# A change to a kernel

A Trainium2 kernel in raw Bass. Each change is traced through the code before it is run; then its result is given, and at the end why.

## The inputs

From the reference program:

~~~python
D_MODEL = 1024
BATCH = 1
SEQ = 512
DEPTH = 2
MEM_LEN = 256
DA_HEADS = 8
DA_HEAD_DIM = 64
DA_V_DIM = 2 * DA_HEAD_DIM
DA_WIDTH = DA_HEADS * DA_V_DIM
QK_WIDTH = DA_HEADS * 2 * DA_HEAD_DIM
LAMBDA_INIT_SCALE = 0.1
CONV_WIDTH = 512
CONV_K = 3
MEM_HEADS = 4
MEM_HEAD_DIM = 128
MEM_WIDTH = MEM_HEADS * MEM_HEAD_DIM
N_BRANCH = 3
ROPE_THETA = 10000.0
Q_BLOCK = 128
N_EXPERTS = 16
N_GROUPS = 4
EXPERTS_PER_GROUP = N_EXPERTS // N_GROUPS
TOP_K = 2
D_FF_EXPERT = 512
EXPERT_BLOCK = 128
LN_EPS = 1e-5
RMS_EPS = 1e-5
DEEPNORM_ALPHA = (2 * DEPTH) ** 0.25
DEEPNORM_BETA = (8 * DEPTH) ** -0.25
IN_SIZES = (QK_WIDTH, QK_WIDTH, DA_WIDTH, CONV_WIDTH, CONV_WIDTH, CONV_WIDTH, MEM_WIDTH, N_BRANCH * D_MODEL)
IN_COLS = sum(IN_SIZES)
IN_SPLITS = tuple(sum(IN_SIZES[:i + 1]) for i in range(len(IN_SIZES) - 1))
DEPTH_2 = 1
RWKV_WIDTH = D_MODEL // 2
RWKV_HEAD = 64
RWKV_HEADS = RWKV_WIDTH // RWKV_HEAD
DECAY_RANK = 64
AAA_RANK = 64
GATE_RANK = 128
LNX_EPS = 64e-5
def setup_inputs(seed=0):
    out = dict(first_inputs(seed))
    for name, value in second_inputs(seed + 1).items():
        if name != "x":
            out[name + "_2"] = value
    return out
def setup_inputs(seed=0):
    import zlib
    import numpy as np
    out = dict(_drawn_inputs(seed))
    spreads = {}
    factors = {'lambda_q1': 5.809,
     'lambda_q2': 4.24,
     'lambda_k2': 4.194,
     'diff_subln_g': 8.0,
     'router_bias': 6.678,
     'b_gate_2': 8.0,
     'rwkv_w2_2': 8.0,
     'rwkv_lnx_b_2': 4.518,
     's5_a_re_2': 200.0,
     's5_b_glu_2': 8.0,
     'ffn_conv_b_2': 3.472,
     's5_a_im_2': 34.576,
     's5_b_re_2': 47.888,
     's5_b_im_2': 47.624,
     's5_c_re_2': 47.864,
     's5_c_im_2': 48.096,
     's5_log_step_2': 37.2}
    for name, (base, spread) in spreads.items():
        noise = np.random.default_rng([zlib.crc32(name.encode()), seed]).standard_normal(out[name].shape)
        drawn = base * np.exp(spread * noise) if base else spread * noise
        out[name] = __import__('jax').numpy.asarray(drawn.astype(out[name].dtype))
    for name, factor in factors.items():
        out[name] = (out[name] * factor).astype(out[name].dtype)
    return out
~~~

## The kernel

This version passes the check below. Parts that the changes do not touch are left out, as marked.

~~~python
from contextlib import ExitStack, nullcontext
import math
import numpy as np
import concourse.bass as bass
from concourse import mybir
F32 = mybir.dt.float32
I32 = mybir.dt.int32
ALU = mybir.AluOpType
ACT = mybir.ActivationFunctionType
AX = mybir.AxisListType.X
P = 128
SEQ = 512
D = 1024
KT = D // P
TT = SEQ // P
# ... lines 16 to 21 left out
E_N = 16
# ... lines 23 to 26 left out
RING = 4
# ... lines 28 to 30 left out
D_FF = 2816
FF_T = D_FF // P
# ... lines 33 to 73 left out
        self.at, n = {}, 0
# ... lines 75 to 77 left out
        self.total = n
# ... lines 79 to 82 left out
PARAM_WIDTHS += [("router_bias", E_N), ("norm_mix_pre", KT), ("norm_mix_post", KT), ("norm_ffn_pre", KT),
                 ("norm_ffn_post", KT), ("b_gate", 16), ("shift_mu", 14), ("w0", CT), ("a0", CT), ("k_k", CT),
                 ("k_a", CT), ("r_k", CT), ("lnx_w", CT), ("lnx_b", CT), ("s5_re", 16), ("s5_im", 16),
                 ("s5_step", 16), ("s5_d", CT), ("b_glu", CT), ("ffn_conv_w", 3 * 2 * FF_T),
                 ("ffn_conv_b", 2 * FF_T)]
PARAMS = Columns(PARAM_WIDTHS)
# ... lines 89 to 101 left out
def expert_chunks(l):
    names = []
    for n in range(N_BLOCKS):
        names += [("gate", l, n), ("up", l, n)]
        if n:
            names.append(("down", l, n - 1))
    return names + [("down", l, N_BLOCKS - 1)]
S5_STREAM = [("s5_work", 0, 0), ("s5_mats", 0, 0)] + [("s5_tables", 0, _c) for _c in range(4)]
KEPT_SLOTS, KEPT_UNTIL = S5_STREAM[:2], ("in2", 0, 5)
# ... lines 111 to 124 stand in the diff
        out += layer_chunks(l) + expert_chunks(l)
    return out + SECOND
def place_stream(names):
    slot, earlier, filled, kept = [], [], [], set()
    last, total, turn = [None] * RING, [0] * RING, 0
    for i, n in enumerate(names):
        if n == KEPT_UNTIL:
            kept = set()
        while turn in kept:
# ... lines 134 to 140 stand in the diff
            kept.add(turn)
        turn = (turn + 1) % RING
    return slot, earlier, filled
class Banks:
    def __init__(self, ps, full, free):
        self.ps, self.full, self.free = ps, full, free
        self.uses, self.of, self.turn = [0] * 8, {}, 0
    def plan(self, key, bank=None):
        if bank is None:
            bank, self.turn = self.turn, (self.turn + 1) % 8
        self.of[key] = (bank, self.uses[bank])
        self.uses[bank] += 1
    def bank(self, key):
        return self.ps[self.of[key][0]]
    def vacant(self, key):
        b, n = self.of[key]
        return self.free[b], n
    def full_sem(self, key):
        return self.full[self.of[key][0]]
    def made(self, key):
        b, n = self.of[key]
        return self.full[b], n + 1
    def free_sem(self, key):
        return self.free[self.of[key][0]]
    def read_done(self, key):
        b, n = self.of[key]
        return self.free[b], n + 1
class Tally:
    def __init__(self, sem):
        self.sem, self.base, self.made = sem, 0, 0
    def up(self):
        self.made += 1
        return self.sem
    def at(self, n):
        return self.sem, self.base + n
    def last(self):
        return self.sem, self.made
class Machine:
    def __init__(self, nc, ctx, dram):
# ... lines 180 to 189 left out
        self.B = [sb(f"B{i}", [P, KT, SEQ]) for i in range(6)]
        self.tmp = sb("tmp", [P, 4, SEQ])
# ... lines 192 to 208 left out
        self.index = {n: i for i, n in enumerate(self.stream)}
        self.slot_at, self.earlier, self.filled = place_stream(self.stream)
        self.issued = 0
        self.last_uses = {}
# ... lines 213 to 217 left out
    def c(self, name):
        return self.const[:, CONST_NAMES.index(name), :]
    def p(self, name, i=None):
        a, b = PARAMS.at[name]
        return self.par[:, a:b] if i is None else self.par[:, a + i:a + i + 1]
    def tally(self, name):
        if name not in self.tallies:
            self.tallies[name] = Tally(self.sem(name))
        return self.tallies[name]
    def landed(self, name):
        i = self.index[name]
# ... lines 229 to 234 stand in the diff
    def issue_weights(self, block):
        @block.sync
        def _(sp):
            static = {n: i for i, n in enumerate(static_names())}
            while self.issued < len(self.stream):
                i = self.issued
                name = self.stream[i]
                kind, l, n = name
                if i == 1:
                    sp.wait_ge(self.ring_full[0], 16)
                    sp.wait_ge(self.x_loaded, 16)
                    for dst, src in ((self.const[:, :, :], self.dram["consts"]), (self.par[:, :], self.dram["params"]),
                                     (self.rt[:, 3 * P:4 * P], self.dram["consts"][:, CONST_NAMES.index("causal"), :])):
                        sp.dma_start(dst, src).then_inc(self.loaded, 16)
                        self.load_n += 16
                if kind in EXPERT_PART and n >= E_N and l not in self.routed:
                    break
                if self.earlier[i] is not None:
                    if self.earlier[i] not in self.last_uses:
                        break
                    sp.wait_ge(*self.last_uses[self.earlier[i]])
                slot, full = self.ring[self.slot_at[i]], self.ring_full[self.slot_at[i]]
                if kind in EXPERT_PART and n < E_N:
                    src = self.dram["w_expert"][(l * E_N + n) * 3 + EXPERT_PART[kind], :, :]
                    sp.dma_start(slot[:, :], src).then_inc(full, 16)
                elif kind in EXPERT_PART:
# ... lines 261 to 263 left out
                    at = e * 3 + (l * E_N * 3 + EXPERT_PART[kind])
                    src = self.dram["w_expert"][bass.ds(at, 1), :, :].rearrange("n p c -> p (n c)")
                    sp.dma_start(slot[:, :], src, cond=used, bounds_check="skip_entire_dma").then_inc(full, 16)
                elif kind == "s5_mats":
                    sp.wait_ge(self.matrix_stored, 16)
                    sp.dma_start(slot[:, 0:1024].rearrange("p (a b c) -> p a b c", a=2, c=P), self.dram["s5_b"]).then_inc(full, 16)
                    sp.dma_start(slot[:, 1024:2560], self.dram["s5_scaled_c"]).then_inc(full, 16)
                elif kind == "s5_tables":
# ... lines 272 to 278 stand in the diff
    def stage(self):
        for s in self.tallies.values():
            s.base = s.made
        return self.nc.Block()
def load_inputs(m):
    d = m.dram
    with m.stage() as block:
        @block.scalar
        def _(act):
            for dst, src in ((m.B[4][:, 0, :].bitcast(I32), d["positions"]), (m.small[:, :], d["small"])):
                act.dma_start(dst, src).then_inc(m.table_inputs, 16)
            act.dma_start(m.XT[:, :, :], d["xT"]).then_inc(m.x_loaded, 16)
            act.dma_start(m.B[4][:, 1, :], d["lambdas"]).then_inc(m.lambdas_loaded, 16)
            act.wait_ge(m.table_inputs, 2 * 16)
        @block.vector
        def _(dve):
            dve.memset(m.B[5][:, 0:2, :], 0.0)
            dve.memset(m.rt[:, 0:3 * P], 0.0)
        m.issue_weights(block)
def angle_tables(m):
# ... lines 299 to 301 left out
        def _(dve):
            pos = m.B[4][:, 0, :].bitcast(I32)
            dve.tensor_copy(ang[:, :], pos).then_inc(m.tally("dve_step").up(), 1)
            dve.wait_ge(*m.tally("dve_step").last())
            dve.tensor_scalar(ang[:, :], ang[:, :], m.small[:, INV_FREQ], None, ALU.mult).then_inc(m.tally("dve_step").up(), 1)
            dve.wait_ge(*m.tally("dve_step").last())
            reduce_angle(m, dve, ang, k)
    with m.stage() as block:
        @block.sync
        def _(sp):
            for dst, src in ((m.memT[:, :, :], m.dram["memT"]), (m.wr[:, :, :], m.dram["w_router"])):
                sp.dma_start(dst, src).then_inc(m.memory_loaded, 16)
        @block.scalar
        def _(act):
            act.activation(m.sin[:, :], ang[:, :], ACT.Sin)
            act.activation(half[:, :], ang[:, :], ACT.Sin, scale=0.5).then_inc(m.tally("half_sine").up(), 1)
        @block.vector
        def _(dve):
            dve.wait_ge(*m.tally("half_sine").at(1))
            dve.tensor_tensor(half[:, :], half[:, :], half[:, :], ALU.mult).then_inc(m.tally("dve_step").up(), 1)
            dve.wait_ge(*m.tally("dve_step").last())
            dve.tensor_scalar(m.cos[:, :], half[:, :], -2.0, 1.0, ALU.mult, ALU.add)
def reduce_angle(m, dve, ang, k):
    dve.tensor_scalar(k[:, :], ang[:, :], 1.0 / (2.0 * math.pi), MAGIC, ALU.mult, ALU.add).then_inc(m.tally("dve_step").up(), 1)
    dve.wait_ge(*m.tally("dve_step").last())
    dve.tensor_scalar(k[:, :], k[:, :], -MAGIC, None, ALU.add).then_inc(m.tally("dve_step").up(), 1)
    dve.wait_ge(*m.tally("dve_step").last())
    for part in (TWO_PI_1, TWO_PI_2, TWO_PI_3):
        dve.scalar_tensor_tensor(ang[:, :], k[:, :], -part, ang[:, :], ALU.mult, ALU.add).then_inc(m.tally("dve_step").up(), 1)
        dve.wait_ge(*m.tally("dve_step").last())
    dve.tensor_scalar(ang[:, :], ang[:, :], 3.1415925, -3.1415925, ALU.min, ALU.max).then_inc(m.tally("dve_step").up(), 1)
    dve.wait_ge(*m.tally("dve_step").last())
def project(m, pe, key, w, col, kts=KT, rhs=None):
    rhs = rhs or (lambda k: m.XT[:, k, :])
    pe.wait_ge(*m.banks.vacant(key))
    bank = m.banks.bank(key)
    for k in range(kts):
        ins = pe.matmul(bank[:, :], w(k, col), rhs(k), start=k == 0, stop=k == kts - 1)
    ins.then_inc(m.banks.full_sem(key), 1)
def by512(slot):
    v = slot[:, :].rearrange("p (k n) -> p k n", k=8)
    return lambda k, c: v[:, k, c * P:(c + 1) * P]
# ... lines 344 to 346 left out
def qkv(m, l):
    bk = m.banks
    raw = [m.B[3], m.B[4]]
    out = [m.B[0], m.B[1]]
    tiles = [(w, j) for w in range(2) for j in range(KT)]
    with m.stage() as block:
# ... lines 353 to 361 left out
        def _(pe):
# ... lines 363 to 370 left out
            for i, (w, j) in enumerate(tiles):
                name = ("in", l, i // 4)
                pe.wait_ge(*m.landed(name))
# ... lines 374 to 379 left out
            for n in range(8):
                half, t = n // 4, n % 4
                name = ("in", l, 4 + half)
                pe.wait_ge(*m.landed(name))
# ... lines 384 to 394 left out
        def _(act):
            for w, j in tiles:
                act.wait_ge(*bk.made(("qk", l, w, j)))
                bank = bk.bank(("qk", l, w, j))
                act.activation(raw[w][:, j, :], bank[:, :], ACT.Copy).then_inc(m.tally("raw_tile").up(), 1)
            for n in range(8):
                half, t = n // 4, n % 4
                act.wait_ge(*bk.made(("v", l, n)))
                bank = bk.bank(("v", l, n))
                act.activation(m.B[2][:, 2 * t + half, :], bank[:, :], ACT.Copy).then_inc(bk.free_sem(("v", l, n)), 1)
        @block.vector
        def _(dve):
            for i, (w, j) in enumerate(tiles):
# ... lines 408 to 411 left out
                tmp = m.T[i % 2]
                dve.tensor_tensor(tmp[:, :], bank[:, :], m.sin[:, :], ALU.mult).then_inc(m.tally("dve_step").up(), 1)
                dve.wait_ge(*m.tally("dve_step").last())
                dve.tensor_tensor(out[w][:, j, :], out[w][:, j, :], tmp[:, :], ALU.add).then_inc(bk.free_sem(("rot", l, w, j)), 1)
                dve.wait_ge(*bk.read_done(("rot", l, w, j)))
        m.issue_weights(block)
def lam_vectors(m):
    lb = m.B[4][:, 1, :].rearrange("p (n d) -> p n d", d=64)
    dots, exps = m.v[:, 2:6], m.v[:, 50:54]
    with m.stage() as block:
        @block.vector
        def _(dve):
            dve.wait_ge(m.lambdas_loaded, 16)
            dve.tensor_tensor(m.T[0][:, 0:256].rearrange("p (n d) -> p n d", d=64), lb[:, 0:8:2, :], lb[:, 1:8:2, :], ALU.mult).then_inc(m.tally("dve_step").up(), 1)
# ... lines 426 to 430 left out
            for l in range(DEPTH):
                lam_init = 0.8 - 0.6 * math.exp(-0.3 * l)
                dve.tensor_tensor(m.v[:, 6:7], exps[:, 2 * l + 1:2 * l + 2], exps[:, 2 * l:2 * l + 1], ALU.subtract).then_inc(m.tally("dve_step").up(), 1)
                dve.wait_ge(*m.tally("dve_step").last())
                dve.tensor_scalar(m.v[:, 47 + 2 * l:48 + 2 * l], m.v[:, 6:7], -lam_init, None, ALU.add).then_inc(m.tally("dve_step").up(), 1)
                dve.wait_ge(*m.tally("dve_step").last())
        @block.scalar
        def _(act):
            act.wait_ge(*m.tally("lambda_dots").at(1))
            act.activation(exps, dots, ACT.Exp).then_inc(m.tally("lambda_exps").up(), 1)
def softmax_attention(m, l, kind, n_heads, comps, keys_of, score, values, out, scale, buf, mask, clear=False):
    bk = m.banks
# ... lines 443 to 446 left out
    with m.stage() as block:
# ... lines 448 to 492 left out
            def _(pool):
                for n in range(N_BLOCKS):
                    pool.dma_start(m.dram["slots_x"][n * P:(n + 1) * P, :], m.B[5][:, 0:2, :]).then_inc(m.pool_dma, 16)
                    m.pool_n += 16
                pool.wait_ge(m.pool_dma, m.pool_n)
# ... lines 498 to 503 left out
        def finish(act, h):
            act.wait_ge(*bk.made(key("pv", h)))
            bank = bk.bank(key("pv", h))
            act.activation(out[:, h, :], bank[:, :], ACT.Copy).then_inc(bk.free_sem(key("pv", h)), 1)
# ... lines 508 to 542 left out
                    dve.tensor_tensor(v[:, 24:26], v[:, 20 + s:22 + s], v[:, 46 + 2 * l:48 + 2 * l], ALU.mult).then_inc(m.tally("dve_step").up(), 1)
                    dve.wait_ge(*m.tally("dve_step").last())
                    dve.tensor_scalar(m.T[0][:, 0:nk], prob[i % 2][1][:, 0:nk], v[:, 25:26], None, ALU.mult).then_inc(m.tally("dve_step").up(), 1)
# ... lines 546 to 553 left out
        def _(act):
            for i in range(n_u + 2):
                if i < n_u:
# ... lines 557 to 570 left out
                    act.activation(v[:, 30:31], v[:, 16 + s:17 + s], ACT.Copy).then_inc(m.tally("probs").up(), 1)
                if i >= 2:
# ... lines 573 to 579 left out
                    act.activation(mixT[u % 2][:, 0:nk], bank[:, 0:nk], ACT.Copy).then_inc(bk.free_sem(key("T", u)), 1)
# ... lines 581 to 584 left out
def attention(m, l):
    q, k, v = m.B[0], m.B[1], m.B[2]
    tmp = m.B[4]
# ... lines 588 to 596 left out
def conv_and_memory_inputs(m, l):
    bk = m.banks
# ... lines 599 to 603 left out
    with m.stage() as block:
# ... lines 605 to 611 left out
        def _(pe):
            for j in range(16):
                name = ("in", l, 6 + j // 4)
                pe.wait_ge(*m.landed(name))
# ... lines 616 to 625 left out
            pe.wait_ge(*m.landed(("mem_kv", l, 0)))
# ... lines 627 to 666 left out
            dve.tensor_scalar(m.v[:, 32:33], m.p(f"subln{l}"), 1.0 - lam_init, None, ALU.mult).then_inc(m.tally("dve_step").up(), 1)
# ... lines 668 to 678 left out
                dve.tensor_tensor(att[:, h, :], att[:, h, :], sq[:, h, :], ALU.mult).then_inc(m.tally("dve_step").up(), 1)
# ... lines 680 to 684 left out
                dve.tensor_tensor(zt, m.B[0][:, 4 + j, :], m.B[1][:, j, :], ALU.mult).then_inc(m.tally("dve_step").up(), 1)
                dve.wait_ge(*m.tally("dve_step").last())
                dve.tensor_scalar(y, zt, w(2), None, ALU.mult).then_inc(m.tally("dve_step").up(), 1)
                dve.wait_ge(*m.tally("dve_step").last())
                dve.scalar_tensor_tensor(y[:, 1:SEQ], zt[:, 0:SEQ - 1], w(1), y[:, 1:SEQ], ALU.mult, ALU.add).then_inc(m.tally("dve_step").up(), 1)
                dve.wait_ge(*m.tally("dve_step").last())
                dve.scalar_tensor_tensor(y[:, 2:SEQ], zt[:, 0:SEQ - 2], w(0), y[:, 2:SEQ], ALU.mult, ALU.add).then_inc(m.tally("dve_step").up(), 1)
                dve.wait_ge(*m.tally("dve_step").last())
                dve.tensor_tensor(y, y, m.B[0][:, j, :], ALU.mult).then_inc(m.tally("dve_step").up(), 1)
                dve.wait_ge(*m.tally("dve_step").last())
        m.issue_weights(block)
def memory_attention(m, l):
    tmp = m.B[4]
# ... lines 698 to 708 left out
        self.col = [V[:, 16 * i:16 * i + 16] for i in range(15)]
# ... lines 710 to 830 left out
    bk = m.banks
# ... lines 832 to 867 left out
                act.activation(sig[:, i % 4, :], bank[:, :], ACT.Sigmoid).then_inc(bk.free_sem(("gate", l, b, j)), 1)
# ... lines 869 to 894 left out
                dve.tensor_tensor(merged[:, j, :], merged[:, j, :], t, ALU.add).then_inc(m.tally("dve_step").up(), 1)
# ... lines 896 to 911 left out
    bk = m.banks
# ... lines 913 to 916 left out
        def _(pe):
            for j in range(KT):
                name = ("out", l, j // 4)
                pe.wait_ge(*m.landed(name))
                project(m, pe, ("mix", l, j), by512(m.slot_of(name)), j % 4, KT, lambda k: m.B[0][:, k, :])
                if j % 4 == 3:
                    m.last_use(name, ("mix", l, j))
        @block.vector
        def _(dve):
            for j in range(KT):
                dve.wait_ge(*bk.made(("mix", l, j)))
                bank = bk.bank(("mix", l, j))
                dve.scalar_tensor_tensor(m.B[1][:, j, :], m.XT[:, j, :], ALPHA, bank[:, :], ALU.mult, ALU.add).then_inc(bk.free_sem(("mix", l, j)), 1)
        m.issue_weights(block)
def layer_norm(m, l, which):
    bk = m.banks
# ... lines 933 to 968 left out
        def _(act):
            for k in range(KT):
                act.wait_ge(*m.tally("deviations").at(k + 1))
                act.activation(sq[:, k, :], t[:, k, :], ACT.Square).then_inc(m.tally("squares").up(), 1)
            act.wait_ge(*bk.read_done(("var", l, which)))
            act.activation(m.T[0][:, :], m.T[0][:, :], ACT.Sqrt).then_inc(m.tally("roots").up(), 1)
            for k in range(KT):
                act.wait_ge(*m.tally("normalised").at(k + 1))
                act.activation(m.XT[:, k, :], t[:, k, :], ACT.Identity, bias=m.p(b, k), scale=m.p(g, k))
        m.issue_weights(block)
def route(m, l):
    bk = m.banks
    R = m.B[5]
    at = [0]
# ... lines 983 to 991 left out
    logit, score, masked, tmp = area(TT, E_N), area(TT, E_N), area(TT, E_N), area(TT, E_N)
    first, second, both, rank = area(TT, E_N), area(TT, E_N), area(TT, E_N), area(TT, E_N)
# ... lines 994 to 1024 left out
        def _(act):
            act.wait_ge(*m.tally("shifted_logits").at(1))
            act.activation(score, logit, ACT.Exp).then_inc(m.tally("probs").up(), 1)
            for i in range(8):
                t, half = i // 2, i % 2
                act.wait_ge(*bk.made(("xtok", l, i)))
                bank = bk.bank(("xtok", l, i))
                act.activation(xtok[:, t, half * 512:(half + 1) * 512], bank[:, :], ACT.Copy).then_inc(bk.free_sem(("xtok", l, i)), 1)
# ... lines 1033 to 1039 left out
            dve.tensor_reduce(m1, logit, AX, ALU.max).then_inc(m.tally("dve_step").up(), 1)
# ... lines 1041 to 1043 left out
            dve.tensor_reduce(s1, score, AX, ALU.add).then_inc(m.tally("dve_step").up(), 1)
# ... lines 1045 to 1047 left out
            dve.tensor_tensor(score, score, bc(s1), ALU.mult).then_inc(m.tally("dve_step").up(), 1)
            dve.wait_ge(*m.tally("dve_step").last())
            dve.tensor_reduce(gmax, score.rearrange("p t (g e) -> p t g e", g=G_N), AX, ALU.max).then_inc(m.tally("dve_step").up(), 1)
            dve.wait_ge(*m.tally("dve_step").last())
            dve.tensor_reduce(m1, gmax, AX, ALU.max).then_inc(m.tally("dve_step").up(), 1)
            dve.wait_ge(*m.tally("dve_step").last())
            dve.tensor_tensor(gtmp, gmax, m1.unsqueeze(2).broadcast_to([P, TT, G_N]), ALU.is_equal).then_inc(m.tally("dve_step").up(), 1)
            dve.wait_ge(*m.tally("dve_step").last())
            dve.tensor_tensor(gtmp, gtmp, gkey, ALU.mult).then_inc(m.tally("dve_step").up(), 1)
            dve.wait_ge(*m.tally("dve_step").last())
            dve.tensor_reduce(m1, gtmp, AX, ALU.max).then_inc(m.tally("dve_step").up(), 1)
            dve.wait_ge(*m.tally("dve_step").last())
            dve.tensor_tensor(gsel, gtmp, m1.unsqueeze(2).broadcast_to([P, TT, G_N]), ALU.is_equal).then_inc(m.tally("dve_step").up(), 1)
# ... lines 1061 to 1063 left out
            dve.tensor_tensor(v4(masked), v4(score), g4, ALU.mult).then_inc(m.tally("dve_step").up(), 1)
            dve.wait_ge(*m.tally("dve_step").last())
            dve.tensor_scalar(gtmp, gsel, -1.0, None, ALU.add).then_inc(m.tally("dve_step").up(), 1)
            dve.wait_ge(*m.tally("dve_step").last())
            dve.tensor_tensor(v4(masked), v4(masked), gtmp.unsqueeze(3).broadcast_to([P, TT, G_N, 4]), ALU.add).then_inc(m.tally("dve_step").up(), 1)
            dve.wait_ge(*m.tally("dve_step").last())
            for best, top in ((first, m1), (second, m2)):
                dve.tensor_reduce(top, masked, AX, ALU.max).then_inc(m.tally("dve_step").up(), 1)
                dve.wait_ge(*m.tally("dve_step").last())
                dve.tensor_tensor(tmp, masked, bc(top), ALU.is_equal).then_inc(m.tally("dve_step").up(), 1)
                dve.wait_ge(*m.tally("dve_step").last())
                dve.tensor_tensor(tmp, tmp, ekey, ALU.mult).then_inc(m.tally("dve_step").up(), 1)
                dve.wait_ge(*m.tally("dve_step").last())
                dve.tensor_reduce(s1, tmp, AX, ALU.max).then_inc(m.tally("dve_step").up(), 1)
                dve.wait_ge(*m.tally("dve_step").last())
                dve.tensor_tensor(best, tmp, bc(s1), ALU.is_equal).then_inc(m.tally("dve_step").up(), 1)
                dve.wait_ge(*m.tally("dve_step").last())
                dve.tensor_scalar(tmp, best, -4.0, None, ALU.mult).then_inc(m.tally("dve_step").up(), 1)
                dve.wait_ge(*m.tally("dve_step").last())
                dve.tensor_tensor(masked, masked, tmp, ALU.add).then_inc(m.tally("dve_step").up(), 1)
# ... lines 1084 to 1158 left out
        def _(pool):
            pool.wait_ge(m.pool_dma, m.pool_n)
            for i in range(2):
                for t in range(TT):
                    pool.indirect_dma_start(m.dram["slots_x"], bass.IndirectOffsetOnAxis(ap=m.slot[:, i, t:t + 1], axis=0),
                                            xtok[:, t, :], None).then_inc(m.pool_dma, 16)
                    m.pool_n += 16
            pool.wait_ge(m.pool_dma, m.pool_n)
# ... lines 1167 to 1323 left out
    def at(self, n):
        return self.sems[n % 2], self.base[n % 2] + 16 * (n // 2 + 1)
# ... lines 1326 to 1332 left out
        def _(pool):
            for t in range(TT):
                for i in range(2):
                    pool.indirect_dma_start(g[i][:, t, :], None, m.dram["slots_y"],
                                            bass.IndirectOffsetOnAxis(ap=m.slot[:, i, t:t + 1], axis=0)).then_inc(m.pool_dma, 16)
                    m.pool_n += 16
            pool.wait_ge(m.pool_dma, m.pool_n)
# ... lines 1340 to 1355 left out
        def _(pe):
            pe.wait_ge(*m.tally("combined_rows").at(TT))
            for j in range(KT):
                pe.wait_ge(*bk.vacant(("fT", l, j)))
                bank = bk.bank(("fT", l, j))
                for t in range(TT):
                    ins = pe.transpose(bank[:, t * P:(t + 1) * P], g[0][:, t, j * P:(j + 1) * P], m.c("ident"))
                ins.then_inc(bk.full_sem(("fT", l, j)), 1)
# ... lines 1364 to 1369 left out
        def _(act):
            for k in range(KT):
                act.activation(sq[:, k, :], src[:, k, :], ACT.Square).then_inc(m.tally("squares").up(), 1)
            act.wait_ge(*bk.read_done(("ms", tag)))
            act.activation(m.T[0][:, :], m.T[0][:, :], ACT.Sqrt).then_inc(m.tally("roots").up(), 1)
        @block.tensor
        def _(pe):
            pe.wait_ge(*bk.vacant(("ms", tag)))
            bank = bk.bank(("ms", tag))
            for k in range(KT):
                pe.wait_ge(*m.tally("squares").at(k + 1))
                ins = pe.matmul(bank[:, :], m.c("ones_over_d"), sq[:, k, :], start=k == 0, stop=k == KT - 1)
            ins.then_inc(bk.full_sem(("ms", tag)), 1)
        @block.vector
        def _(dve):
            dve.wait_ge(*bk.made(("ms", tag)))
            bank = bk.bank(("ms", tag))
            dve.tensor_scalar(m.T[0][:, :], bank[:, :], 1e-6, None, ALU.add).then_inc(bk.free_sem(("ms", tag)), 1)
            dve.wait_ge(*m.tally("roots").at(1))
            dve.reciprocal(m.T[1][:, :], m.T[0][:, :]).then_inc(m.tally("dve_step").up(), 1)
            dve.wait_ge(*m.tally("dve_step").last())
            for k in range(KT):
                finish_tile(dve, k)
# ... lines 1393 to 1410 left out
        def _(act):
            for dst, src in ((m.lora, m.dram["lora"]), (m.reset, m.dram["rows"][:, 0, :])):
                act.dma_start(dst, src).then_inc(m.loaded, 16)
                m.load_n += 16
            act.dma_start(m.dram["x_kept"], m.XT[:, :, :]).then_inc(m.stored, 16)
            m.store_n += 16
        @block.vector
        def _(dve):
            dve.tensor_tensor(m.eye, m.c("ident")[:, 0:64], m.c("ident")[:, 64:P], ALU.add)
# ... lines 1420 to 1424 left out
def mixer(m):
# ... lines 1426 to 1464 left out
    with m.stage() as block:
# ... lines 1466 to 1470 left out
        turn = [0]
        def plan(*key):
            bk.plan(key, RW_BANKS[turn[0] % len(RW_BANKS)])
            turn[0] += 1
# ... lines 1475 to 1524 left out
        def _(pe):
# ... lines 1526 to 1590 left out
            def gram(name, tg):
                left, right = grams[name]
# ... lines 1593 to 1780 left out
        def _(act):
            act.dma_start(m.dram["h_kept"], m.B[0][:, :, :]).then_inc(m.stored, 16)
            m.store_n += 16
            for n, j in enumerate(PROJECTED):
                act.wait_ge(*bk.made(("p2", j)))
                bank = bk.bank(("p2", j))
                if j >= 14:
                    act.activation(u[:, j - 14, :], bank[:, :], ACT.Copy).then_inc(bk.free_sem(("p2", j)), 1)
                    act.wait_ge(*bk.read_done(("p2", j)))
                    act.activation(m.v[:, 60:61], u[:, j - 14, 0:1], ACT.Copy).then_inc(m.tally("s5_inputs").up(), 1)
# ... lines 1791 to 1794 left out
                act.activation(raw[i % 4], bank[:, :], ACT.Copy).then_inc(bk.free_sem(("p2", j)), 1)
# ... lines 1796 to 1799 left out
            for j in range(CT):
# ... lines 1801 to 1805 left out
                act.activation(g[:, j, :], bk.bank(("rate", "g", j))[:, :], ACT.Copy).then_inc(bk.free_sem(("rate", "g", j)), 1)
            act.wait_ge(m.stored, m.store_n)
            for j in range(CT):
                act.wait_ge(*m.tally("shifted_tile").at(SHIFTED.index(4 + j) + 1))
# ... lines 1810 to 1818 left out
            def evict(key, out, view=lambda b: b):
                act.wait_ge(*bk.made(key))
                act.activation(out, view(bk.bank(key)), ACT.Copy).then_inc(bk.free_sem(key), 1)
# ... lines 1822 to 1855 left out
            for c in range(4):
                act.wait_ge(*bk.read_done(("sy", c)))
                act.activation(u[:, c, :], u[:, c, :], ACT.Gelu_apprx_tanh).then_inc(m.tally("s5_gelu").up(), 1)
# ... lines 1859 to 1885 left out
        def _(dve):
            def s5():
                for s in range(n_s):
# ... lines 1889 to 1891 left out
                    dve.wait_ge(*m.landed(("s5_tables", 0, s // 4)))
# ... lines 1893 to 1912 left out
                    dve.tensor_tensor(vi, vi, p2, ALU.subtract).then_inc(step.up(), 1)
# ... lines 1914 to 1942 left out
            for i, j in enumerate(SHIFTED):
                dve.wait_ge(*bk.read_done(("p2", j)))
                src, d = raw[i % 4], diff[i % 2]
                dve.tensor_tensor(d[:, 1:SEQ], src[:, 0:SEQ - 1], src[:, 1:SEQ], ALU.subtract)
                dve.tensor_scalar(d[:, 0:1], src[:, 0:1], -1.0, None, ALU.mult).then_inc(step.up(), 1)
                dve.wait_ge(*step.last())
                dve.scalar_tensor_tensor(dest[j], d, m.p("shift_mu", j), src, ALU.mult, ALU.add).then_inc(m.tally("shifted_tile").up(), 1)
# ... lines 1950 to 2027 left out
            for tg in range(TT + 1):
# ... lines 2029 to 2061 left out
                if tg < TT:
# ... lines 2063 to 2066 left out
                    for i in range(2):
                        dve.wait_ge(*bk.made(("G", tg, i)))
                        both = gt[:, 2 * i:2 * i + 2].rearrange("p s c k -> p (s c) k")
                        view = bk.bank(("G", tg, i))[:, :].rearrange("p (c k) -> p c k", k=64)
                        dve.tensor_tensor(both, view, m.eye.unsqueeze(1).broadcast_to([P, 8, 64]), ALU.add).then_inc(bk.free_sem(("G", tg, i)), 1)
# ... lines 2072 to 2079 left out
def second_merge(m):
# ... lines 2081 to 2085 left out
    with m.stage() as block:
# ... lines 2087 to 2090 left out
        def _(pe):
            for b, j in jobs:
                g = ("in2", 0, 5 + 2 * b + j // 4)
                pe.wait_ge(*m.landed(g))
# ... lines 2095 to 2098 left out
                pe.wait_ge(*m.landed(w))
# ... lines 2100 to 2103 left out
        def _(act):
            for i, (b, j) in enumerate(jobs):
                act.wait_ge(*bk.made(("gate2", b, j)))
                bank = bk.bank(("gate2", b, j))
                if i >= 4:
                    act.wait_ge(*bk.read_done(("branch2", *jobs[i - 4])))
                act.activation(sig[:, i % 4, :], bank[:, :], ACT.Sigmoid, bias=m.p("b_gate", 8 * b + j)).then_inc(bk.free_sem(("gate2", b, j)), 1)
# ... lines 2111 to 2125 left out
def second_out(m):
    bk = m.banks
    with m.stage() as block:
# ... lines 2129 to 2131 left out
        def _(pe):
            for j in range(KT):
                name = ("out2", 0, j // 4)
                pe.wait_ge(*m.landed(name))
                project(m, pe, ("mix2", j), by512(m.slot_of(name)), j % 4, KT, lambda k: m.B[2][:, k, :])
                if j % 4 == 3:
                    m.last_use(name, ("mix2", j))
        @block.vector
        def _(dve):
            for j in range(KT):
                dve.wait_ge(*bk.made(("mix2", j)))
                bank = bk.bank(("mix2", j))
                dve.tensor_copy(m.B[1][:, j, :], bank[:, :]).then_inc(bk.free_sem(("mix2", j)), 1)
# ... lines 2145 to 2196 stand in the diff
    with m.stage() as block:
        for c in range(KT):
            bk.plan(("fd", c))
        @block.tensor
        def _(pe):
            for k in range(FF_T):
                name = ("ffn_down", 0, k // 4)
                pe.wait_ge(*m.landed(name))
                slot = by1024(m.slot_of(name))
                for c in range(KT):
# ... lines 2207 to 2209 left out
                    ins = pe.matmul(bank[:, :], slot(k % 4, c), hidden_tile(m, k), start=k == 0, stop=k == FF_T - 1)
                    if k == FF_T - 1:
                        ins.then_inc(bk.full_sem(("fd", c)), 1)
                if k % 4 == 3:
                    used = m.tally("chunk_used")
                    ins.then_inc(used.up(), 1)
                    m.last_uses[m.index[name]] = (used.sem, used.made)
        @block.vector
        def _(dve):
            for c in range(KT):
                dve.wait_ge(*bk.made(("fd", c)))
                bank = bk.bank(("fd", c))
                dve.tensor_copy(m.B[1][:, c, :], bank[:, :]).then_inc(bk.free_sem(("fd", c)), 1)
# ... lines 2223 to 2246 left out
def store(m, src, name="out"):
    with m.stage() as block:
        @block.scalar
        def _(act):
            act.dma_start(m.dram[name], src).then_inc(m.stored, 16)
            m.store_n += 16
            act.wait_ge(m.stored, m.store_n)
            act.wait_ge(m.pool_dma, m.pool_n)
            for i in range(RING):
                act.wait_ge(m.ring_full[i], max(f for f, at in zip(m.filled, m.slot_at) if at == i))
# ... lines 2257 to 2290 left out
def _params(i):
    par = np.zeros((P, PARAMS.total), np.float32)
    def put(name, a):
        lo, hi = PARAMS.at[name]
# ... lines 2295 to 2354 left out
def host_arrays(i):
    i = {k: np.asarray(v) for k, v in i.items()}
    const, rows, small = constants()
    tiles = lambda a: np.ascontiguousarray(a.T.reshape(KT, P, -1).transpose(1, 0, 2))
# ... lines 2359 to 2374 left out
def kernel(**inputs):
# ... lines 2376 to 2379 left out
    dram = {k[3:]: nc.dram_tensor(k, v.shape, mybir.dt.from_np(v.dtype), kind="ExternalInput").ap()
            for k, v in arrays.items()}
    dram["slots_x"] = nc.dram_tensor("slots_x", (N_BLOCKS * P, D), F32, kind="Internal").ap()
    dram["slots_y"] = nc.dram_tensor("slots_y", (N_BLOCKS * P, D), F32, kind="Internal").ap()
    dram["h_kept"] = nc.dram_tensor("h_kept", (P, KT, SEQ), F32, kind="Internal").ap()
    dram["s5_tables"] = nc.dram_tensor("s5_tables", (4, P, 4096), F32, kind="Internal").ap()
    dram["s5_scaled_c"] = nc.dram_tensor("s5_scaled_c", (P, 1536), F32, kind="Internal").ap()
    dram["x_kept"] = nc.dram_tensor("x_kept", (P, KT, SEQ), F32, kind="Internal").ap()
    dram["out"] = nc.dram_tensor("out_xT", (P, KT, SEQ), F32, kind="ExternalOutput").ap()
# ... lines 2389 to 2392 left out
~~~

## The check

Each version is built for the chip and then run in the instruction-level simulator with its race detector on. The run must end, and the outputs must be finite and agree with the reference within bounds. A version can fail by a data race, a semaphore race, a deadlock, NaN or inf, wrong values, a read of memory that it has not written, or a refusal by the build. The simulator fills memory that was never written with NaN and refuses most reads of bytes that still belong to an earlier tile. The race detector takes semaphore waits and drains, with what follows from them, as order. Queue order serves between TensorE's matmuls and transposes, except in the row-tile case below; on another engine it does not order a compute instruction's write after an earlier compute instruction's read, whatever the distance. It also counts as data races, when nothing orders them, two engines on one PSUM bank and 32-partition quadrant, reads included; two matmuls from different row tiles of one tiling mode into one bank and quadrant; and two Pool instructions in which different Q7 cores both read or both write the same 16 partitions, the cores being counted from each operand's start partition. A wait on an engine's compute instruction covers its earlier compute instructions. Most reads of SBUF or PSUM bytes last written under another tensor's name are refused, padding included.

## Change 1, to the kernel above

~~~diff
--- before.py
+++ after.py
@@ -111,14 +111,15 @@
 SECOND = [("in2", 0, j) for j in (3, 4, 1, 0, 2)] + S5_STREAM + [("glu", 0, 0), ("in2", 0, 5), ("br_rwkv", 0, 0), ("in2", 0, 6),
                                                                  ("in2", 0, 7), ("br_s5", 0, 0), ("in2", 0, 8),
                                                                  ("out2", 0, 0), ("out2", 0, 1)]
-SECOND += [("ffn_up", 0, _j) for _j in range(FF_T // 2)]
+SECOND += [(_kind, 0, _j) for _j in range(FF_T // 2) for _kind in ("ffn_up", "ffn_sums")]
 SECOND += [("ffn_down", 0, _j) for _j in range(6)]
+UNFILLED = ("s5_work", "ffn_sums")
 EXPERT_PART = {"gate": 0, "up": 1, "down": 2}
 def static_names():
     out = []
     for l in range(DEPTH):
         out += layer_chunks(l)
-    return out + [n for n in SECOND if n not in S5_STREAM]
+    return out + [n for n in SECOND if n not in S5_STREAM and n[0] not in UNFILLED]
 def stream_names():
     out = []
     for l in range(DEPTH):
@@ -134,7 +135,7 @@
             turn = (turn + 1) % RING
         slot.append(turn)
         earlier.append(last[turn])
-        total[turn] += {"s5_work": 0, "s5_mats": 32}.get(n[0], 16)
+        total[turn] += 0 if n[0] in UNFILLED else 32 if n[0] == "s5_mats" else 16
         filled.append(total[turn])
         last[turn] = i
         if n in KEPT_SLOTS:
@@ -229,6 +230,8 @@
         return self.ring_full[self.slot_at[i]], self.filled[i]
     def slot_of(self, name):
         return self.ring[self.slot_at[self.index[name]]]
+    def slot_vacant(self, name):
+        return self.last_uses[self.earlier[self.index[name]]]
     def last_use(self, name, key):
         b, use = self.banks.of[key]
         self.last_uses[self.index[name]] = (self.banks.full[b], use + 1)
@@ -272,7 +275,7 @@
                     for stored in self.tables_stored:
                         sp.wait_ge(stored, 8 * 16)
                     sp.dma_start(slot[:, :], self.dram["s5_tables"][n, :, :]).then_inc(full, 16)
-                elif kind != "s5_work":
+                elif kind not in UNFILLED:
                     src = self.dram["w_static"][static[name], :, :]
                     sp.dma_start(slot[:, :], src).then_inc(full, 16)
                 self.issued += 1
@@ -2145,52 +2148,158 @@
         m.issue_weights(block)
 def hidden_tile(m, j):
     return m.B[2 + j // 8][:, j % 8, :]
+HALF = SEQ // 2
 def ffn_up(m):
     bk = m.banks
-    h = lambda k: m.B[0][:, k, :]
-    z = [m.B[5][:, i, :] for i in range(4)]
-    y = [m.B[5][:, 4 + i, :] for i in range(4)]
-    order = [(j, i) for j in range(FF_T // 2) for i in range(2)]
-    tiles = [(j, i, p) for j, i in order for p in range(2)]
+    pairs = [(j, i) for j in range(FF_T // 2) for i in range(2)]
+    z_tiles = [m.B[5][:, i, :] for i in range(4)] + [m.tmp[:, i, :] for i in range(4)]
+    z = lambda j, i, p: z_tiles[4 * (j % 2) + 2 * i + p]
+    y = lambda i, p: m.B[5][:, 4 + 2 * i + p, :]
+    quarter = lambda b, k, n: b[:, 4 * k:4 * k + 4, HALF * n:HALF * n + HALF]
+    hq = lambda k, n: quarter(m.B[0], k, n)
+    tq = m.B[1][:, :, :].rearrange("p (q a) (b t) -> p q (a b) t", q=4, b=2)
+    T1, T2, T3, T4 = (tq[:, q] for q in range(4))
+    weight = lambda j: m.slot_of(("ffn_up", 0, j))[:, :].rearrange("p (k c) -> p k c", c=SEQ)
+    wq = lambda j, p, k: quarter(weight(j), k, p)
+    sums = lambda j: m.slot_of(("ffn_sums", 0, j))[:, :].rearrange("p (q k c) -> p q k c", q=4, c=HALF)
+    S1, S2, S3, S4 = range(4)
+    lo, hi = slice(0, HALF), slice(HALF, SEQ)
     with m.stage() as block:
-        for t in tiles:
-            bk.plan(("ff", *t))
+        for j in range(FF_T // 2):
+            for i in range(2):
+                bk.plan(("ffx", j, i))
+            for i in range(2):
+                bk.plan(("ffz", j, i))
         @block.tensor
         def _(pe):
-            for j, i, p in tiles:
-                pe.wait_ge(*m.landed(("ffn_up", 0, j)))
-                project(m, pe, ("ff", j, i, p), by512(m.slot_of(("ffn_up", 0, j))), 2 * p + i, KT, h)
-                if (i, p) == (1, 1):
-                    m.last_use(("ffn_up", 0, j), ("ff", j, i, p))
-        def gelu(act, n):
-            act.wait_ge(*m.tally("convolved").at(n + 1))
-            act.activation(y[n % 4], y[n % 4], ACT.Gelu_apprx_tanh).then_inc(m.tally("gelu_done").up(), 1)
+            def product(out, left, right, i, start):
+                for k in range(4):
+                    ins = pe.matmul(out, left[:, k, i * P:(i + 1) * P], right[:, k, :], start=start and k == 0, stop=k == 3,
+                                    skip_group_check=not start)
+                return ins
+            for j in range(FF_T // 2):
+                name = ("ffn_up", 0, j)
+                x = lambda i: bk.bank(("ffx", j, i))[:, lo]
+                zz = lambda i: bk.bank(("ffz", j, i))[:, lo]
+                w2 = lambda i: bk.bank(("ffz", j, i))[:, hi]
+                both = 2 * j + 1
+                pe.wait_ge(*m.landed(name))
+                for i in range(2):
+                    pe.wait_ge(*bk.vacant(("ffx", j, i)))
+                    product(x(i), wq(j, 0, 0), hq(0, 0), i, True).then_inc(m.tally("ff_p1").up(), 1)
+                pe.wait_ge(*m.tally("token_sums").at(1))
+                pe.wait_ge(*m.tally("weight_sums").at(4 * j + 1))
+                for i in range(2):
+                    pe.wait_ge(*bk.vacant(("ffz", j, i)))
+                    product(zz(i), sums(j)[:, S1], T1, i, True).then_inc(m.tally("ff_p5").up(), 1)
+                pe.wait_ge(*m.tally("token_sums").at(2))
+                pe.wait_ge(*m.tally("weight_sums").at(4 * j + 2))
+                for i in range(2):
+                    pe.wait_ge(*m.tally("ff_p1_kept").at(both + i))
+                    product(x(i), sums(j)[:, S2], T2, i, False).then_inc(m.tally("ff_p6").up(), 1)
+                pe.wait_ge(*m.tally("weight_sums").at(4 * j + 3))
+                for i in range(2):
+                    pe.wait_ge(*m.tally("ff_p5_kept").at(both + i))
+                    product(zz(i), sums(j)[:, S4], hq(1, 1), i, False).then_inc(m.tally("ff_p3").up(), 1)
+                pe.wait_ge(*m.tally("token_sums").at(3))
+                pe.wait_ge(*m.tally("weight_sums").at(4 * j + 4))
+                for i in range(2):
+                    pe.wait_ge(*m.tally("ff_p6_kept").at(both + i))
+                    product(x(i), sums(j)[:, S3], T3, i, False).then_inc(m.tally("ff_p7").up(), 1)
+                m.last_uses[m.index[("ffn_sums", 0, j)]] = m.tally("ff_p7").last()
+                for i in range(2):
+                    product(w2(i), wq(j, 0, 1), hq(1, 0), i, True).then_inc(bk.full_sem(("ffz", j, i)), 1)
+                pe.wait_ge(*m.tally("token_sums").at(4))
+                for i in range(2):
+                    pe.wait_ge(*m.tally("ff_corner").at(both + i))
+                    product(x(i), wq(j, 1, 1), T4, i, False).then_inc(bk.full_sem(("ffx", j, i)), 1)
+                m.last_use(name, ("ffx", j, 1))
+        def gelu(act, j, i):
+            act.wait_ge(*m.tally("convolved").at(4 * j + 2 * i + 1))
+            act.activation(y(i, 0), y(i, 0), ACT.Gelu_apprx_tanh).then_inc(m.tally("gelu_done").up(), 1)
         @block.scalar
         def _(act):
-            for n, (j, i, p) in enumerate(tiles):
-                act.wait_ge(*bk.made(("ff", j, i, p)))
-                bank = bk.bank(("ff", j, i, p))
-                if n >= 4:
-                    act.wait_ge(*m.tally("convolved").at(n - 3))
-                act.activation(z[n % 4], bank[:, :], ACT.Copy).then_inc(bk.free_sem(("ff", j, i, p)), 1)
-                if p == 1:
-                    gelu(act, n - 1)
+            for j in range(FF_T // 2):
+                if j >= 2:
+                    act.wait_ge(*m.tally("convolved").at(4 * (j - 1)))
+                for i in range(2):
+                    act.wait_ge(*m.tally("ff_p1").at(2 * j + i + 1))
+                    act.activation(z(j, i, 0)[:, lo], bk.bank(("ffx", j, i))[:, lo], ACT.Copy).then_inc(m.tally("ff_p1_kept").up(), 1)
+                if j:
+                    gelu(act, j - 1, 0)
+                for i in range(2):
+                    act.wait_ge(*m.tally("ff_p5").at(2 * j + i + 1))
+                    act.activation(z(j, i, 1)[:, hi], bk.bank(("ffz", j, i))[:, lo], ACT.Copy).then_inc(m.tally("ff_p5_kept").up(), 1)
+                for i in range(2):
+                    act.wait_ge(*m.tally("ff_p6").at(2 * j + i + 1))
+                    act.activation(z(j, i, 0)[:, hi], bk.bank(("ffx", j, i))[:, lo], ACT.Copy).then_inc(m.tally("ff_p6_kept").up(), 1)
+                if j:
+                    gelu(act, j - 1, 1)
+                for i in range(2):
+                    act.wait_ge(*bk.made(("ffx", j, i)))
+                    act.activation(z(j, i, 1)[:, lo], bk.bank(("ffx", j, i))[:, lo], ACT.Copy).then_inc(bk.free_sem(("ffx", j, i)), 1)
+            for i in range(2):
+                gelu(act, FF_T // 2 - 1, i)
+        @block.gpsimd
+        def _(pool):
+            for j in range(FF_T // 2):
+                pool.wait_ge(*m.landed(("ffn_up", 0, j)))
+                pool.wait_ge(*m.slot_vacant(("ffn_sums", 0, j)))
+                made, out = m.tally("weight_sums"), sums(j)
+                pool.tensor_tensor(out[:, S1], wq(j, 1, 0), wq(j, 1, 1), ALU.add).then_inc(made.up(), 1)
+                pool.wait_ge(*made.at(4 * j + 1))
+                pool.tensor_tensor(out[:, S2], out[:, S1], wq(j, 0, 0), ALU.subtract).then_inc(made.up(), 1)
+                pool.wait_ge(*made.at(4 * j + 2))
+                pool.tensor_tensor(out[:, S4], wq(j, 0, 1), out[:, S2], ALU.subtract).then_inc(made.up(), 1)
+                pool.tensor_tensor(out[:, S3], wq(j, 0, 0), wq(j, 1, 0), ALU.subtract).then_inc(made.up(), 1)
         @block.vector
         def _(dve):
-            for n, (j, i, p) in enumerate(tiles):
+            def convolve(j, i, p):
                 col = 2 * j + i + FF_T * p
                 w = lambda tap: m.p("ffn_conv_w", tap * 2 * FF_T + col)
-                dve.wait_ge(*bk.read_done(("ff", j, i, p)))
-                dve.tensor_scalar(y[n % 4], z[n % 4], w(2), m.p("ffn_conv_b", col), ALU.mult, ALU.add).then_inc(m.tally("dve_step").up(), 1)
-                dve.wait_ge(*m.tally("dve_step").last())
-                dve.scalar_tensor_tensor(y[n % 4][:, 1:SEQ], z[n % 4][:, 0:SEQ - 1], w(1), y[n % 4][:, 1:SEQ], ALU.mult, ALU.add).then_inc(m.tally("dve_step").up(), 1)
-                dve.wait_ge(*m.tally("dve_step").last())
-                dve.scalar_tensor_tensor(y[n % 4][:, 2:SEQ], z[n % 4][:, 0:SEQ - 2], w(0), y[n % 4][:, 2:SEQ], ALU.mult, ALU.add).then_inc(m.tally("convolved").up(), 1)
-                if p == 1:
-                    dve.wait_ge(*m.tally("convolved").at(n + 1))
-                    dve.wait_ge(*m.tally("gelu_done").at(n // 2 + 1))
-                    dve.tensor_tensor(hidden_tile(m, 2 * j + i), y[(n - 1) % 4], y[n % 4], ALU.mult).then_inc(m.tally("dve_step").up(), 1)
-                    dve.wait_ge(*m.tally("dve_step").last())
+                src, dst = z(j, i, p), y(i, p)
+                dve.tensor_scalar(dst, src, w(2), m.p("ffn_conv_b", col), ALU.mult, ALU.add).then_inc(m.tally("dve_step").up(), 1)
+                dve.wait_ge(*m.tally("dve_step").last())
+                dve.scalar_tensor_tensor(dst[:, 1:SEQ], src[:, 0:SEQ - 1], w(1), dst[:, 1:SEQ], ALU.mult, ALU.add).then_inc(m.tally("dve_step").up(), 1)
+                dve.wait_ge(*m.tally("dve_step").last())
+                dve.scalar_tensor_tensor(dst[:, 2:SEQ], src[:, 0:SEQ - 2], w(0), dst[:, 2:SEQ], ALU.mult, ALU.add).then_inc(m.tally("convolved").up(), 1)
+            def gate(j, i):
+                dve.wait_ge(*m.tally("convolved").at(4 * j + 2 * i + 2))
+                dve.wait_ge(*m.tally("gelu_done").at(2 * j + i + 1))
+                dve.tensor_tensor(hidden_tile(m, 2 * j + i), y(i, 0), y(i, 1), ALU.mult).then_inc(m.tally("dve_step").up(), 1)
+                dve.wait_ge(*m.tally("dve_step").last())
+            def hidden_pair(j):
+                for i in range(2):
+                    dve.wait_ge(*bk.read_done(("ffx", j, i)))
+                    dve.wait_ge(*bk.read_done(("ffz", j, i)))
+                convolve(j, 0, 0)
+                convolve(j, 0, 1)
+                convolve(j, 1, 0)
+                gate(j, 0)
+                convolve(j, 1, 1)
+                gate(j, 1)
+            made = m.tally("token_sums")
+            dve.tensor_tensor(T1, hq(0, 1), hq(0, 0), ALU.subtract).then_inc(made.up(), 1)
+            dve.wait_ge(*made.at(1))
+            dve.tensor_tensor(T2, hq(1, 1), T1, ALU.subtract).then_inc(made.up(), 1)
+            dve.tensor_tensor(T3, hq(1, 1), hq(0, 1), ALU.subtract).then_inc(made.up(), 1)
+            dve.wait_ge(*made.at(2))
+            dve.tensor_tensor(T4, hq(1, 0), T2, ALU.subtract).then_inc(made.up(), 1)
+            for j in range(FF_T // 2):
+                if j:
+                    hidden_pair(j - 1)
+                for i in range(2):
+                    dve.wait_ge(*m.tally("ff_p6_kept").at(2 * j + i + 1))
+                    dve.wait_ge(*m.tally("ff_p3").at(2 * j + i + 1))
+                    dve.tensor_tensor(z(j, i, 0)[:, hi], bk.bank(("ffz", j, i))[:, lo], z(j, i, 0)[:, hi], ALU.add)
+                for i in range(2):
+                    dve.wait_ge(*m.tally("ff_p5_kept").at(2 * j + i + 1))
+                    dve.wait_ge(*m.tally("ff_p7").at(2 * j + i + 1))
+                    dve.tensor_tensor(z(j, i, 1)[:, hi], bk.bank(("ffx", j, i))[:, lo], z(j, i, 1)[:, hi], ALU.add).then_inc(m.tally("ff_corner").up(), 1)
+                for i in range(2):
+                    dve.wait_ge(*bk.made(("ffz", j, i)))
+                    dve.tensor_tensor(z(j, i, 0)[:, lo], bk.bank(("ffz", j, i))[:, hi], z(j, i, 0)[:, lo], ALU.add).then_inc(bk.free_sem(("ffz", j, i)), 1)
+            hidden_pair(FF_T // 2 - 1)
         m.issue_weights(block)
 def ffn_down(m):
     bk = m.banks
~~~

### Trace

1. The diff, hunk by hunk.
 - `SECOND` and `UNFILLED`: the stream alternates `ffn_up` j and `ffn_sums` j (11 pairs). The sums entries take a ring slot but no DMA, and are dropped from `static_names`.
 - `place_stream`: the fill count adds 0 for unfilled kinds, 32 for `s5_mats`, 16 otherwise.
 - `slot_vacant`: returns the last use of the slot's earlier occupant.
 - `issue_weights`: no DMA for unfilled kinds.
 - `ffn_up`: a seven-product scheme with 128x256 outputs. Four banks per j (`ffx` and `ffz`, i = 0, 1), T1..T4 in `B[1]`, S1..S4 in the sums slot, z in `B[5][0:4]` and `tmp`, y in `B[5][4:8]`. New tallies: `ff_p1`, `ff_p5`, `ff_p6`, `ff_p3`, `ff_p7`, the three `_kept`, `ff_corner`, `token_sums`, `weight_sums`. Pool joins the stage.

2. Stream. RING is 4. With no slot kept after `("in2",0,5)`, the occupant four places back of `ffn_sums` 0 is `("in2",0,8)`, and of `ffn_sums` 1 it is `("out2",0,1)`. For j >= 2, `ffn_up` j follows `ffn_up` j-2 and `ffn_sums` j follows `ffn_sums` j-2. Does `slot_vacant` find its key when Pool's body is built? The tensor body comes first and stores every `ffn_sums` j through `m.last_uses[...] = m.tally("ff_p7").last()`, and `second_out` sets `out2` 1. The line that sets `in2` 8 is left out. Fill counts stay at 16 per real DMA, since sums adds 0.

3. Algebra. Let A_pk be `wq(j,p,k)` transposed and B_kn be `hq(k,n)`. Pool forms S1 = A10+A11, S2 = S1-A00, S4 = A01-S2, S3 = A00-A10. Vector forms T1 = B01-B00, T2 = B11-T1, T3 = B11-B01, T4 = B10-T2. x goes through P1 = A00·B00, +P6 (S2·T2), +P7 (S3·T3), +A11·T4. zz is P5 (S1·T1), then +P3 (S4·B11).
 Outputs: `z(j,i,0)[lo]` = P1 + A01·B10. `z(j,i,0)[hi]` = (P1+P6) + (P5+P3). `z(j,i,1)[hi]` = P5 + (P1+P6+P7). `z(j,i,1)[lo]` is x at the end. These are the four Winograd blocks, with T4's sign turned so that the last product is added. Columns 256p + 128i equal the old index 2p+i. The values are right if the order holds.

4. Written bits. The first product into x and into zz has start=True; the later ones add where the bits are set. The `w2` product has start=True in the `ffz` bank, which clears bits over the whole 2 KiB bank by the Trainium skill's PSUM page but keeps the data. Nothing adds to zz afterwards, so no sum is lost.

5. Sums slot. Pool writes S1, waits 4j+1, writes S2, waits 4j+2, then S4 (tick 4j+3) and S3 (4j+4). PE waits 4j+1 for S1, 4j+2 for S2, 4j+3 for S4, 4j+4 for S3. For j = 2 Pool waits `ff_p7` at 2, PE's last read of S for j = 0. The weight slot is refilled only after `ffx` (j,1) is full, and PE passed 4j+4 before that, so Pool's weight reads are covered. Both inputs and outputs are fp32 in SBUF, legal for Pool.

6. z, y and gelu. For j >= 2 ACT waits `convolved` at 4(j-1): at j = 2 that is 4, all four convolutions of j = 0, which last read parity 0. At j = 10 it is 36, those of j = 8. The gelu value 4j+2i+1 matches order (0,0),(0,1),(1,0),(1,1). `gate` waits `gelu_done` 2j+i+1. y(i,p) is rewritten a trip later, after the gate's own `dve_step` wait. The final `hidden_pair(10)` meets ACT's closing gelus.

7. Is there a cycle? DVE in trip j first runs `hidden_pair(j-1)`, whose gate 0 needs ACT's gelu after the p1 copies of j, and gate 1 needs the p6 copies of j. PE reaches p6 of j after Pool's sums, p1_kept and vacancy of banks; none of these needs `hidden_pair(j-1)`, because the banks alternate over eight and `ffz` j needs only the release of j-2. No cycle appears.

8. Bank `ffx`, accessor by accessor. PE P1; ACT reads it (`ff_p1_kept`); PE P6 waits that at 2j+1+i. ACT reads (`ff_p6_kept`); PE P7 waits that. DVE reads after `ff_p7` and raises `ff_corner`; PE's last product waits `ff_corner` at 2j+1+i. ACT reads after `made` and frees. Every handover is ordered.

9. Bank `ffz`, likewise. PE P5; ACT reads `[:, lo]` and raises `ff_p5_kept`; PE P3 waits for it and raises `ff_p3`. Then DVE waits `ff_p3` at 2j+i+1 and executes `dve.tensor_tensor(z(j, i, 0)[:, hi], bk.bank(("ffz", j, i))[:, lo], z(j, i, 0)[:, hi], ALU.add)`, with no increment of its own. PE's next access to the same bank is `product(w2(i), wq(j, 0, 1), hq(1, 0), i, True)` into `[:, hi]`. What makes PE wait for DVE's read?

10. PE's waits between P3 and `w2`, for j = 0: `token_sums` at 3, `weight_sums` at 4, `ff_p6_kept` at 1 and at 2. `token_sums` comes from DVE operations issued before its trip 0, `weight_sums` from Pool, and `ff_p6_kept` from ACT, whose path to that point depends on no DVE add of this j. The only tick that would cover the read is `ff_corner`, and PE waits for it after both `w2` products. For j = 5 the waits are `weight_sums` 24 and `ff_p6_kept` 11 and 12, with the same gap; for j = 10 again.

11. Could disjoint columns excuse it? DVE reads columns 0..255 and PE writes 256..511, but both are one bank and all four quadrants. The Trainium skill's PSUM page states that a TensorE write and a VectorE read on one bank and quadrant collide even at disjoint columns, and that the guard must be by bank. After P3 comes only P7 (eight matmuls) before `w2`, while DVE may still be in `hidden_pair(j-1)` or waiting for `ff_p6_kept`, so overlap is realistic as well as unordered.

12. The remaining `ffz` accesses: the `[:, hi]` read waits `made`, raised by `w2`, and frees the bank; the next occupant waits `vacant`. Those are ordered. The T tiles are protected by `token_sums` 1 to 4.

13. Weighing. Values, ring slots and progress all hold. The single fault is the `ffz` bank in every trip: DVE's read of zz and PE's `w2` write have no semaphore path in either direction, on every schedule. It is met first at j = 0. The forecast is a data race reported as a PSUM bank conflict.

Verdict before the run: it fails with a data race (chance of passing: 5 in 100).

### Result

The version failed with a data race.

~~~text
PsumBankConflict: PSUM bank conflict (core 0): PE WRITE(bank5) and the earlier DVE READ(bank5) both use PSUM bank 5, partitions 0-31, and nothing orders them: the earlier instruction is DVE instruction #2033 and engine PE is only synchronized with DVE instructions through #2031.
Prior Instruction I-20116 : DVE TensorTensor wait:S[ff_p3]>=1 out=[dt.float32@B5_set+256:[[4096, 128], [1, 256]]] in=[dt.float32@bank5_set:[[512, 128], [1, 256]], dt.float32@B5_set+256:[[4096, 128], [1, 256]]] op=AluOpType.add 
Current Instruction I-18996 :  PE Matmult out=[dt.float32@bank5_set+256:[[512, 128], [1, 256]]] in=[dt.float32@B0_set+2048:[[4096, 128], [1, 256]], dt.float32@ring2_set+2048:[[4096, 128], [1, 128]]] start_tensor_calc=True stop_tensor_calc=False tile_size=(128, 128) tile_position=(0, 0) 
~~~

## Trying a fix

Steps 9 to 11 found it. Bank 5 is `ffz` of j = 0; DVE #2033 is the add waiting for `ff_p3` at 1, and PE's columns from 256 are `w2`. #2031 matches T3, the `token_sums` 3 wait. PE needs `ff_corner` before `w2`: each corner add follows both zz reads, without another semaphore.

~~~diff
--- before.py
+++ after.py
@@ -2209,4 +2209,5 @@
                 m.last_uses[m.index[("ffn_sums", 0, j)]] = m.tally("ff_p7").last()
                 for i in range(2):
+                    pe.wait_ge(*m.tally("ff_corner").at(both + i))
                     product(w2(i), wq(j, 0, 1), hq(1, 0), i, True).then_inc(bk.full_sem(("ffz", j, i)), 1)
                 pe.wait_ge(*m.tally("token_sums").at(4))
~~~

The count 2j+1+i is raised after both zz reads of trip j, so both `w2` writes are ordered in all 11 trips. A new cycle is the risk: `ff_corner` needs P7, already issued, and `hidden_pair(j-1)`, whose last gelu ACT runs after the P6 copies and before it waits for `ffx`. None needs `w2` of j. What remains is a fault hidden behind this one or the accuracy of the seven-product sums against the bounds. Chance of passing: 88 in 100.

The patched version passed the check.

The run confirms that the wait for `ff_corner` before `w2` closes the fault and adds no deadlock; the patched version was not run on a chip. It cures the fault with more order than needed: `w2` of each i also waits for that i's `ffx` corner add, and for i = 0 the zz read of i = 1 as well, so those overlaps are given up. A tally raised by the zz add itself would also do. That #2031 is T3 is an inference.

## Why change 1 failed

The deciding rule is the checker's bank-and-quadrant rule, which the Trainium skill's PSUM page also states, disjoint columns included. Before the change each `ff` key had its own bank turn: one copy by ACT read the whole bank and raised its `free_sem`, and the next PE product waited for `vacant`.

A chip would be harmed if the accesses overlapped: that page reports `PSUM_COLLISION` and wrong read data.

The trace in hindsight. The forecast was right. Steps 9 to 11 decided it: no increment on the low-half read, PE's waits counted (24, 11 and 12 at j = 5 hold), and collision by bank.

Step 11 has one false reason: before `w2`, DVE may be "waiting for `ff_p6_kept`". PE itself waits for that tally at `both` and `both + 1` ahead of P7, so both ticks have been reached when `w2` issues. DVE may still be in `hidden_pair(j-1)` for j >= 1.

The patched version keeps the products, banks, sums slots, z layout and tallies. Its pass therefore supports steps 2, 3, 5, 6 and 8 under the simulator. Step 7's absence of a cycle is supported with the added wait in place. Step 2 rests on a left-out line for the last use of `("in2",0,8)`. The pass showed no second fault.

To carry over. When a change packs two results into column halves of one PSUM bank, check that every other engine's read of the first half is covered by a signal, its own or that of a later compute instruction or drain of that engine, and that the matmul writing the second half waits for that signal or for one that follows from it. Where the first half is still intact after that matmul, it also serves to make the read wait for the matmul. Order between the matmuls, or a wait such as `ff_corner` placed after that matmul, does not cover it.
